# A change to a kernel

A Trainium2 kernel in Tile. Each change is traced through the code before it is run; then its result is given, and at the end why.

## The inputs

From the reference program:

~~~python
D_MODEL = 1024
BATCH = 1
SEQ = 512
DEPTH = 2
DEC_BATCH = 1
DEC_SEQ = 512
PAST_LEN = 128
GRID_W = 64
ROPE_THETA = 10000.0
EPS = 1e-6
NEG = -1e30
Q_BLOCK = 128
HEAD_DIM = 64
N_BRANCH = 4
BRANCH_W = 256
A_HEADS = 4
A_NOPE = 64
A_ROPE = 32
A_V = 64
A_Q_LORA = 256
A_KV_LORA = 128
A_IN = A_Q_LORA + A_KV_LORA + A_ROPE
B_HEADS = 4
B_KV = 2
B_IN = (B_HEADS + 2 * B_KV) * HEAD_DIM
C_HEADS = 4
C_KV = 2
C_WINDOW = 128
C_BLOCK = 128
C_IN = (C_HEADS + 2 * C_KV) * HEAD_DIM
D_HEADS = 4
D_KV = 2
D_GROUPS = ((128, 1), (512, 4), (2048, 16))
D_BLOCK = 64
D_GROUP_IN = (D_HEADS + 2 * D_KV) * HEAD_DIM
D_IN = len(D_GROUPS) * D_GROUP_IN
GATE_IN = N_BRANCH * BRANCH_W
MERGE_IN = N_BRANCH * D_MODEL
N_IN = A_IN + B_IN + C_IN + D_IN + GATE_IN + MERGE_IN
kernel_name = "hybrid_gated_parallel_encoder"
_drawn_inputs = setup_inputs
def setup_inputs(seed: int = 0) -> dict:
    key = jax.random.key(seed)
    ks = jax.random.split(key, 16)
    f = jnp.float32
    def gain(k, shape):
        return jnp.ones(shape, f) + 0.02 * jax.random.normal(k, shape, f)
    return {
        'x_prompt': jax.random.normal(ks[0], (BATCH, SEQ, D_MODEL), f),
        'x_sample': jax.random.normal(ks[1], (DEC_BATCH, DEC_SEQ, D_MODEL), f),
        'norm_in': gain(ks[2], (DEPTH, D_MODEL)),
        'w_in': jax.random.normal(ks[3], (DEPTH, D_MODEL, N_IN), f) * D_MODEL ** -0.5,
        'a_q_norm': gain(ks[4], (DEPTH, A_Q_LORA)),
        'w_q_up': jax.random.normal(ks[5], (DEPTH, A_Q_LORA, A_HEADS * (A_NOPE + A_ROPE)), f) * A_Q_LORA ** -0.5,
        'a_kv_norm': gain(ks[6], (DEPTH, A_KV_LORA)),
        'w_kv_up': jax.random.normal(ks[7], (DEPTH, A_KV_LORA, A_HEADS * (A_NOPE + A_V)), f) * A_KV_LORA ** -0.5,
        'b_q_norm': gain(ks[8], (DEPTH, HEAD_DIM)),
        'b_k_norm': gain(ks[9], (DEPTH, HEAD_DIM)),
        'c_sink': 0.5 * jax.random.normal(ks[10], (DEPTH, C_HEADS), f),
        'w_branch': jax.random.normal(ks[11], (DEPTH, N_BRANCH, BRANCH_W, D_MODEL), f) * BRANCH_W ** -0.5,
        'w_out': jax.random.normal(ks[12], (DEPTH, D_MODEL, D_MODEL), f) * D_MODEL ** -0.5,
        'final_norm': gain(ks[13], (D_MODEL,)),
    }
def setup_inputs(seed=0):
    import zlib
    import numpy as np
    out = dict(_drawn_inputs(seed))
    spreads = {}
    factors = {'norm_in': 8.0,
     'a_q_norm': 8.0,
     'a_kv_norm': 8.0,
     'b_q_norm': 8.0,
     'b_k_norm': 8.0,
     'c_sink': 8.0,
     'final_norm': 2.744}
    for name, (base, spread) in spreads.items():
        noise = np.random.default_rng([zlib.crc32(name.encode()), seed]).standard_normal(out[name].shape)
        drawn = base * np.exp(spread * noise) if base else spread * noise
        out[name] = __import__('jax').numpy.asarray(drawn.astype(out[name].dtype))
    for name, factor in factors.items():
        out[name] = (out[name] * factor).astype(out[name].dtype)
    return out
~~~

## The kernel

This version passes the check below. Parts that the changes do not touch are left out, as marked.

~~~python
import numpy as np
import concourse.bass as bass
import concourse.tile as tile
from concourse import bass_isa, mybir
from concourse._compat import with_exitstack
F32 = mybir.dt.float32
F32R = mybir.dt.float32r
AF = mybir.ActivationFunctionType
ALU = mybir.AluOpType
RED = bass_isa.ReduceOp
P = 128
T = 512
DM = 1024
NK = DM // P
DEPTH = 2
EPS = 1e-6
NEG = -1e30
SC_A = 96.0**-0.5
SC = 64.0**-0.5
T_D, T_A, T_B, T_C, T_Z, N_T = 0, 12, 15, 19, 23, 31
@with_exitstack
def trunk(ctx, tc, x0, x1, wp, wr, wu, wg, wb, wm, wo, vec, rope, msk, eye, y0, y1):
    nc = tc.nc
    sb = ctx.enter_context(tc.tile_pool(name="sb", bufs=1))
    pp = ctx.enter_context(tc.tile_pool(name="pp", bufs=1, space=bass.MemoryType.PSUM))
    dr = ctx.enter_context(tc.tile_pool(name="dr", bufs=1, space=bass.MemoryType.DRAM))
    mm, act = nc.tensor.matmul, nc.scalar.activation
    tt, stt = nc.vector.tensor_tensor, nc.vector.scalar_tensor_tensor
    ptt = nc.gpsimd.tensor_tensor
    uid = [0]
    share = [0, 0]
    def new(tag, shape, dt=F32, bufs=1):
        uid[0] += 1
        return sb.tile(shape, dt, tag=tag, name=f"{tag}_{uid[0]}", bufs=bufs)
    def bank(tag, bufs):
        uid[0] += 1
        return pp.tile([P, T], F32, tag=tag, name=f"{tag}_{uid[0]}", bufs=bufs)
    def pmm():
        return bank("mm", 4)
    def pss():
        return bank("ss", 2)
    def pso():
        return bank("so", 1)
    def pmi():
        return bank("mi", 1)
    def f(ap):
        return ap.bitcast(F32)
    ident = new("ident", [P, P])
    vecs = new("vecs", [P, vec.shape[1]])
    def vcol(l, j):
        c = l * 24 + j
        return vecs[:, c : c + 1]
    phalf = vecs[:, 59:60]
    ones = new("ones", [P, P])
    nc.vector.memset(ones, 1.0)
    heads = new("heads", [P, P])
    nc.vector.memset(heads, 0.0)
    for h in range(2):
        nc.vector.memset(heads[64 * h : 64 * h + 64, 64 * h : 64 * h + 64], 1.0)
    tabs = {}
    def load_tabs(names=None):
        for n, name in enumerate(("cos", "sin", "bcos", "bsin", "atab")):
            if name not in tabs and (names is None or name in names):
                tabs[name] = new(name, [P, T])
                nc.sync.dma_start(out=tabs[name], in_=rope[n])
        if names is not None:
            return
        nc.sync.dma_start(out=ident, in_=eye)
        tabs["band"] = new("band", [P, 384])
        nc.sync.dma_start(out=tabs["band"], in_=msk[:, 0:384])
        tabs["tri"] = new("tri", [P, 384])
        nc.sync.dma_start(out=tabs["tri"], in_=msk[:, 384:768])
        tabs["blk"] = new("blk", [P, P])
        nc.sync.dma_start(out=tabs["blk"], in_=msk[:, 768:896])
    def piece(src, n, into=None):
        raw = new("wr", [P, 640], F32, 3)
        nc.sync.dma_start(out=raw[:, :n], in_=src)
        if into is None:
            hi = new("wh", [P, 640], F32R, 4)
            lo = new("wl", [P, 640], F32R, 4)
        else:
            hi, lo = into[:, 0, :], into[:, 1, :]
        nc.scalar.copy(out=hi[:, :n], in_=raw[:, :n])
        share[1] += share[0]
        engine = tt if share[1] >= 6 else ptt
        share[1] %= 6
        engine(out=lo[:, :n], in0=raw[:, :n], in1=f(hi[:, :n]), op=ALU.subtract)
        return hi, lo
    def mm3(ps, wh, wl, xh, xl, first, last):
        mm(ps, wh, xh, start=first, stop=False)
        mm(ps, wh, xl, start=False, stop=False)
        mm(ps, wl, xh, start=False, stop=last)
    def project(ps, src, xn, extra=None, pieces=None, t=slice(0, T)):
        for h in range(2):
            wh, wl = pieces[h] if pieces else piece(src[h], src[h].shape[-1])
            for k in range(4):
                s = slice(k * P, (k + 1) * P)
                x = xn[4 * h + k]
                mm3(ps, wh[:, s], wl[:, s], x[:, 0, t], x[:, 1, t], h + k == 0, h * k == 3)
            if extra is not None:
                pb, yy = extra
                s = slice(4 * P, 5 * P)
                mm3(pb, wh[:, s], wl[:, s], yy[h][:, 0, :], yy[h][:, 1, :], h == 0, h == 1)
    def split(hi, lo, src):
        nc.scalar.copy(out=hi, in_=src)
        tt(out=lo, in0=src, in1=f(hi), op=ALU.subtract)
    def rstd(tiles, blocks, dim, tag="rs", pool=False, n=T):
        g = n // 32
        if pool:
            s = tiles[0]
            for t in tiles[1:]:
                tt(out=s, in0=s, in1=t, op=ALU.add)
            a = new("rs", [P, T], F32, 3)
            nc.gpsimd.partition_all_reduce(a[:, :n], s[:, :n], P, RED.add)
            inv = 1.0 / dim
        else:
            ps = pmi()
            for i, sq in enumerate(tiles):
                mm(ps[:, :n], blocks, sq[:, :n], start=i == 0, stop=i == len(tiles) - 1)
            a = new("rs", [P, T], F32, 3)
            act(out=a[:, :n], in_=ps[:, :n], func=AF.Copy, scale=1.0 / dim)
            inv = 1.0
        b = new("rs", [P, T], F32, 3)
        nc.vector.transpose(out=b[:, :n], in_=a[:, :n])
        ms = new("ms", [P, 16], F32, 2)
        nc.vector.tensor_scalar(out=ms[:, :g], in0=b[:, :n].rearrange("p (g j) -> p g j", j=32)[:, :, 0], scalar1=inv, scalar2=EPS, op0=ALU.mult, op1=ALU.add)
        rs = new("rstd", [P, 16], F32, 4)
        ptt(out=rs[:, :g], in0=ms[:, :g], in1=phalf.to_broadcast([P, g]), op=ALU.pow)
        a = new("rs", [P, T], F32, 3)
        nc.vector.tensor_copy(
            out=a[:, :n].rearrange("p (g j) -> p g j", j=32),
            in_=rs[:, :g].rearrange("p (g o) -> p g o", o=1).to_broadcast([P, g, 32]),
        )
        b = new(tag, [P, T], F32, {"rs": 3, "lr": 2}[tag])
        nc.vector.transpose(out=b[:, :n], in_=a[:, :n])
        return b
    def squares(acc, x, k, n=T, apart=False):
        if k == 0:
            acc = new("rx", [P, T], F32, 2)
            nc.scalar.square(out=acc[:, :n], in_=x)
            return acc
        sq = new("rs", [P, T], F32, 3)
        nc.scalar.square(out=sq[:, :n], in_=x)
        if apart:
            return [acc, sq]
        tt(out=acc[:, :n], in0=acc[:, :n], in1=sq[:, :n], op=ALU.add)
        return acc
    def rotary(ps, rows, cos, sin, g=None, gs=None):
        a, b = rows
        x = new("rx", [P, T], F32, 2)
        xs = new("rs", [P, T], F32, 3)
        if g is None:
            tt(out=x[a:b], in0=ps[a:b], in1=cos[a:b], op=ALU.mult)
# ... lines 154 to 162 left out
        tt(out=x[a:b], in0=x[a:b], in1=xs[a:b], op=ALU.add)
        return x
    def perm(ap, dil):
        if dil == 1:
            return ap
        return ap.rearrange("p (c i) -> p i c", c=dil)
    def nat(ap, dil):
        if dil == 1:
            return ap
        return ap.rearrange("p (i c) -> p i c", c=dil)
    def nat_c(ap, dil):
        return ap.rearrange("p (i c) -> p c i", c=dil)
    def pack_q(x, dil=1):
        q = new("qk", [P, 2, T], F32R, 8)
        for h in range(2):
            a = 64 * h
            o = 64 - a
            nc.scalar.copy(out=perm(q[a : a + 64, h, :], dil), in_=nat(x[a : a + 64], dil))
            tt(out=perm(q[o : o + 64, h, :], dil), in0=nat(x[a : a + 64], dil), in1=f(perm(q[a : a + 64, h, :], dil)), op=ALU.subtract)
        return q
    def pack_k(x, a, dil=1):
        k = new("qk", [P, 2, T], F32R, 8)
        own = 0 if a == 0 else 1
        src = nat(x[a : a + 64], dil)
        hi = perm(k[a : a + 64, own, :], dil)
        nc.scalar.copy(out=hi, in_=src)
        o = 64 - a
        nc.scalar.copy(out=perm(k[o : o + 64, 1 - own, :], dil), in_=src)
        tt(out=perm(k[o : o + 64, own, :], dil), in0=src, in1=f(hi), op=ALU.subtract)
        tt(out=perm(k[a : a + 64, 1 - own, :], dil), in0=src, in1=f(hi), op=ALU.subtract)
        return k
    def pack_v(ps):
        v = new("v", [P, 4, P], F32R, 4)
        split(v[:, :, 0:64], v[:, :, 64:128], ps)
        return v
    def flip(src, rows):
        ps = pmi()
        a, b = rows
        n = b - a
        for j in range(4):
            nc.tensor.transpose(ps[:, j * n : (j + 1) * n], src[a:b, j * P : (j + 1) * P], ident[a:b, a:b])
        return ps[:, : 4 * n].rearrange("p (j d) -> p j d", j=4)
    def head_norm(ps, x):
        sq = new("rs", [P, T], F32, 3)
        nc.scalar.square(out=sq, in_=ps)
        tt(out=x, in0=x, in1=rstd([sq], heads, 64), op=ALU.mult)
    def halves(w):
        n = w.shape[-1]
        hi = new("ph", [P, T], F32R, 6)
        lo = new("ph", [P, T], F32R, 6)
        split(hi[:, :n], lo[:, :n], w)
        return hi[:, :n], lo[:, :n]
    def top(t):
        m = new("mr", [P, T], F32, 4)
        nc.gpsimd.partition_all_reduce(m, t, P, RED.max)
        return m
    def total(t):
        s = new("mr", [P, T], F32, 4)
        nc.gpsimd.partition_all_reduce(s, t, P, RED.add)
        return s
    def finish(y, rows, o):
        a, b = rows
        u = new("u", [P, T], F32, 2)
        nc.scalar.copy(out=u[a:b], in_=o[64:128])
        tt(out=y[a:b], in0=o[0:64], in1=u[a:b], op=ALU.add)
    def gate(y, r0, r1, z, l):
        nc.scalar.copy(out=r0[64:128], in_=r1[64:128])
        nc.vector.reciprocal(out=r0, in_=r0)
        stt(out=r0, in0=z, scalar=0.5, in1=r0, op0=ALU.mult, op1=ALU.mult)
        tt(out=y, in0=y, in1=r0, op=ALU.mult)
        out = new("y", [P, 2, T], F32R, 3)
        split(out[:, 0, :], out[:, 1, :], y)
        return out
    def silu(ps):
        t = new("th", [P, T], F32, 2)
        act(out=t, in_=ps, func=AF.Tanh, scale=0.5)
        z = new("z", [P, T], F32, 2)
        stt(out=z, in0=t, scalar=1.0, in1=ps, op0=ALU.add, op1=ALU.mult)
        return z
    def dense_head(scores, v, scale):
        s = new("s", [P, 4 * T], F32, 2)
        for j in range(4):
            ps = pss()
            scores(ps, j)
            act(out=s[:, j * T : (j + 1) * T], in_=ps, func=AF.Copy, scale=scale)
        t = new("mr", [P, T], F32, 4)
        tt(out=t, in0=s[:, 0:T], in1=s[:, T : 2 * T], op=ALU.max)
        for j in (2, 3):
            tt(out=t, in0=t, in1=s[:, j * T : (j + 1) * T], op=ALU.max)
        m = top(t)
        for c in range(2):
            w = s[:, c * 2 * T : (c + 1) * 2 * T]
            w3 = w.rearrange("p (j q) -> p j q", j=2)
            tt(out=w3, in0=w3, in1=m.rearrange("p (o q) -> p o q", o=1).to_broadcast([P, 2, T]), op=ALU.subtract)
            act(out=w, in_=w, func=AF.Exp)
        o = pso()
        for j in range(4):
            w = s[:, j * T : (j + 1) * T]
            ph, pl = halves(w)
            mm(o, v[:, j, :], ph, start=j == 0, stop=False)
            mm(o, v[:, j, :], pl, start=False, stop=j == 3)
        t = new("mr", [P, T], F32, 4)
        ptt(out=t, in0=s[:, 0:T], in1=s[:, T : 2 * T], op=ALU.add)
        for j in (2, 3):
            ptt(out=t, in0=t, in1=s[:, j * T : (j + 1) * T], op=ALU.add)
        return o, total(t)
    def pair_scores(ps, k, ks, q):
        mm(ps, k[:, 0, ks], q, start=True, stop=False)
        mm(ps, k[:, 1, ks], q, start=False, stop=True)
    def dense_pair(q, k, v, z, l):
        y = new("yf", [P, T], F32, 1)
        rr = []
        for h in range(2):
            def scores(ps, j, h=h):
                pair_scores(ps, k, slice(j * P, (j + 1) * P), q[:, h, :])
            o, rs = dense_head(scores, v, SC)
            finish(y, (64 * h, 64 * h + 64), o)
            rr.append(rs)
        return gate(y, rr[0], rr[1], z, l)
    C_OFF = (0, 256, 640, 1024, 1280)
    C_Q = ((0, 256), (0, 384), (128, 512), (256, 512))
    C_M = ((128, 384), (0, 384), (0, 384), (0, 256))
    def window_pair(q, k, v, z, l, sink):
        ss = [new("s", [P, 4 * T], F32, 2) for _ in range(2)]
        for j in range(4):
            a, b = C_Q[j]
            ks = slice(j * P, (j + 1) * P)
            ma, mb = C_M[j]
            if b - a == 256:
                ps = pss()
                pair_scores(ps.rearrange("p (h q) -> p h q", h=2), k, ks, q[:, :, a:b])
                got = [ps[:, 0:256], ps[:, 256:512]]
            else:
                got = []
                for h in range(2):
                    ps = pss()
                    pair_scores(ps[:, : b - a], k, ks, q[:, h, a:b])
                    got.append(ps[:, : b - a])
            for h in range(2):
                stt(out=ss[h][:, C_OFF[j] : C_OFF[j + 1]], in0=got[h], scalar=SC, in1=tabs["tri"][:, ma:mb], op0=ALU.mult, op1=ALU.add)
        y = new("yf", [P, T], F32, 1)
        rr = []
        for h in range(2):
            s = ss[h]
            def fold(eng, op):
                t = new("mr", [P, T], F32, 4)
                eng(out=t[:, 0:256], in0=s[:, 0:256], in1=s[:, 256:512], op=op)
                eng(out=t[:, 256:512], in0=s[:, 1024:1280], in1=s[:, 768:1024], op=op)
                eng(out=t[:, 256:384], in0=t[:, 256:384], in1=s[:, 512:640], op=op)
                eng(out=t[:, 128:256], in0=t[:, 128:256], in1=s[:, 640:768], op=op)
                return t
            m = top(fold(tt, ALU.max))
            nc.vector.tensor_scalar(out=m, in0=m, scalar1=sink[h], scalar2=None, op0=ALU.max)
            for j in range(4):
                a, b = C_Q[j]
                w = s[:, C_OFF[j] : C_OFF[j + 1]]
                tt(out=w, in0=w, in1=m[:, a:b], op=ALU.subtract)
            for c in (0, 640):
                act(out=s[:, c : c + 640], in_=s[:, c : c + 640], func=AF.Exp)
            act(out=m, in_=m, func=AF.Exp, scale=-1.0, bias=sink[h])
            o = pso()
            for n, j in enumerate((1, 2, 0, 3)):
                a, b = C_Q[j]
                w = s[:, C_OFF[j] : C_OFF[j + 1]]
                ph, pl = halves(w)
                mm(o[:, a:b], v[:, j, :], ph, start=n == 0, stop=False, skip_group_check=True)
                mm(o[:, a:b], v[:, j, :], pl, start=False, stop=n == 3, skip_group_check=True)
            finish(y, (64 * h, 64 * h + 64), o)
            rs = total(fold(tt, ALU.add))
            tt(out=rs, in0=rs, in1=m, op=ALU.add)
            rr.append(rs)
        return gate(y, rr[0], rr[1], z, l)
    D_Q = ((0, 256), (256, 512), (64, 320), (192, 448))
    D_K = (0, 3, 1, 2)
    def dilated_pair(qs, ks_, vs, z, l):
        ss = [new("s", [P, 4 * T], F32, 2) for _ in range(2)]
        band, blk = tabs["band"], tabs["blk"]
        moff = (128, 0, 64, 64)
        for n in range(4):
            a, b = D_Q[n]
            j = D_K[n]
            ps = pss()
            pair_scores(ps.rearrange("p (h q) -> p h q", h=2), ks_[0], slice(j * P, (j + 1) * P), qs[0][:, :, a:b])
            for h in range(2):
                stt(out=ss[h][:, n * 256 : n * 256 + 256], in0=ps[:, h * 256 : h * 256 + 256], scalar=SC, in1=band[:, moff[n] : moff[n] + 256], op0=ALU.mult, op1=ALU.add)
        for gi in (1, 2):
            mask = (band[:, 128:256] if gi == 1 else blk).rearrange("p (o q) -> p o q", o=1).to_broadcast([P, 2, P])
            for half in range(2):
                ps = pss()
                for c in range(2):
                    sl = slice((half * 2 + c) * P, (half * 2 + c + 1) * P)
                    pair_scores(ps[:, c * 256 : c * 256 + 256].rearrange("p (h q) -> p h q", h=2), ks_[gi], sl, qs[gi][:, :, sl])
                p4 = ps.rearrange("p (c h q) -> p c h q", c=2, h=2)
                base = 512 + gi * 512 + half * 256
                for h in range(2):
                    stt(out=ss[h][:, base : base + 256].rearrange("p (c q) -> p c q", c=2), in0=p4[:, :, h, :], scalar=SC, in1=mask, op0=ALU.mult, op1=ALU.add)
        rr, tots = [], []
        for h in range(2):
            s = ss[h]
            s4, s16 = s[:, 1024:1536], s[:, 1536:2048]
            def fold(eng, op):
                t = new("mr", [P, T], F32, 4)
                eng(out=nat(t, 4), in0=nat(s[:, 0:512], 4), in1=perm(s4, 4), op=op)
                eng(out=nat(t, 16), in0=nat(t, 16), in1=perm(s16, 16), op=op)
                eng(out=t[:, 64:320], in0=t[:, 64:320], in1=s[:, 512:768], op=op)
                eng(out=t[:, 192:448], in0=t[:, 192:448], in1=s[:, 768:1024], op=op)
                return t
            m = top(fold(tt, ALU.max))
            tt(out=s[:, 0:512], in0=s[:, 0:512], in1=m, op=ALU.subtract)
            tt(out=s[:, 512:768], in0=s[:, 512:768], in1=m[:, 64:320], op=ALU.subtract)
            tt(out=s[:, 768:1024], in0=s[:, 768:1024], in1=m[:, 192:448], op=ALU.subtract)
            act(out=s[:, 0:1024], in_=s[:, 0:1024], func=AF.Exp)
            for gi, dil in ((1, 4), (2, 16)):
                w = s[:, 512 + gi * 512 : 1024 + gi * 512]
                w3 = w.rearrange("p (c i) -> p c i", c=dil)
                tt(out=w3, in0=w3, in1=nat_c(m, dil), op=ALU.subtract)
            act(out=s[:, 1024:2048], in_=s[:, 1024:2048], func=AF.Exp)
            tots.append(fold(ptt, ALU.add))
        acc = []
        for h in range(2):
            s = ss[h]
            o = pso()
            for n, jj in enumerate((0, 1, 2, 3)):
                a, b = D_Q[jj]
                if jj % 2 == 0:
                    ph, pl = halves(s[:, jj * 256 : jj * 256 + 512])
                pc = (jj % 2) * 256
                mm(o[:, a:b], vs[0][:, D_K[jj], :], ph[:, pc : pc + 256], start=n == 0, stop=False, skip_group_check=True)
                mm(o[:, a:b], vs[0][:, D_K[jj], :], pl[:, pc : pc + 256], start=False, stop=n == 3, skip_group_check=True)
            ac = new("u", [P, T], F32, 2)
            nc.scalar.copy(out=ac, in_=o)
            acc.append(ac)
        for gi, dil in ((1, 4), (2, 16)):
            for half in range(2):
# ... lines 397 to 401 left out
                for h in range(2):
                    w = ss[h][:, base : base + 256].rearrange("p (c q) -> p c q", c=2)
                    nc.scalar.copy(out=ph4[:, :, h, :], in_=w)
                    tt(out=pl4[:, :, h, :], in0=w, in1=f(ph4[:, :, h, :]), op=ALU.subtract)
                o = pso()
                for c in range(2):
                    sl = slice(c * 256, c * 256 + 256)
                    mm(o[:, sl], vs[gi][:, half * 2 + c, :], ph[:, sl], start=True, stop=False)
                    mm(o[:, sl], vs[gi][:, half * 2 + c, :], pl[:, sl], start=False, stop=True)
                for h in range(2):
                    if gi == 1:
                        ov = o.rearrange("p (c h q) -> p c h q", c=2, h=2)[:, :, h, :]
                        av = nat_c(acc[h], 4)[:, half * 2 : half * 2 + 2, :]
                        tt(out=av, in0=ov, in1=av, op=ALU.add)
                    else:
                        for c in range(2):
                            ov = o[:, c * 256 + h * 128 : c * 256 + h * 128 + 128].rearrange("p (c i) -> p c i", c=4)
                            b0 = (half * 2 + c) * 4
                            av = nat_c(acc[h], 16)[:, b0 : b0 + 4, :]
                            tt(out=av, in0=ov, in1=av, op=ALU.add)
        y = new("yf", [P, T], F32, 1)
        for h in range(2):
            d = 64 * h
            nc.scalar.copy(out=y[d : d + 64], in_=acc[h][64:128] if h == 0 else acc[h][0:64])
            tt(out=y[d : d + 64], in0=y[d : d + 64], in1=acc[h][d : d + 64], op=ALU.add)
            rr.append(total(tots[h]))
        return gate(y, rr[0], rr[1], z, l)
    saved = [None, None]
    def load(l, q_, xin, yout):
        src = xin if l == 0 else saved[q_]
        xt = []
        for h in range(2):
            xl = new("s", [P, 4 * T], F32, 2)
            nc.scalar.dma_start(out=xl.rearrange("p (k t) -> p k t", k=4), in_=src[:, 4 * h : 4 * h + 4, :])
            xt += [xl[:, k * T : (k + 1) * T] for k in range(4)]
        return xt
    def normalise(l, xt, bc, both):
        xn = []
        for k in range(NK):
            t = xt[k]
            stt(out=t, in0=t, scalar=vcol(l, k), in1=bc, op0=ALU.mult, op1=ALU.mult)
            x = new(f"xn{k}", [P, 2, T], F32R)
            nc.scalar.copy(out=x[:, 0, :], in_=t)
            (ptt if both and k % 2 else tt)(out=x[:, 1, :], in0=t, in1=f(x[:, 0, :]), op=ALU.subtract)
            xn.append(x)
        return xn
    def prepare(l, *args):
        xt = load(l, *args)
        acc = None
        for k in range(NK):
            acc = squares(acc, xt[k], k)
        return normalise(l, xt, rstd([acc], ones, DM, pool=True), False)
    def begin(xin):
        nc.scalar.dma_start(out=vecs, in_=vec)
        warm = new("ms", [P, 16], F32, 2)
        act(out=warm, in_=ones[:, 0:16], func=AF.Exp)
        src = wp[0, T_D + 6 * 1]
        early = [new("s", [P, 4 * T], F32, 2) for _ in range(2)]
        xt = [early[k // 4][:, (k % 4) * T : (k % 4 + 1) * T] for k in range(NK)]
        xg, pieces, acc = [], [], None
        for k in range(NK):
            nc.sync.dma_start(out=xt[k], in_=xin[:, k, :])
            if k % 4 == 0:
                pieces.append(piece(src[k // 4], 512))
            x = new("qk", [P, 2, T], F32R, 8)
            act(out=x[:, 0, :], in_=xt[k], func=AF.Copy, scale=vcol(0, k))
            stt(out=x[:, 1, :], in0=xt[k], scalar=vcol(0, k), in1=f(x[:, 0, :]), op0=ALU.mult, op1=ALU.subtract)
            xg.append(x)
            acc = squares(acc, xt[k], k)
        load_tabs(("cos", "sin"))
        bc = rstd([acc], ones, DM, "lr")
        ct, st = new("u", [P, T], F32, 2), new("u", [P, T], F32, 2)
        xn = normalise(0, xt, bc, True)
        ptt(out=ct, in0=tabs["cos"], in1=bc, op=ALU.mult)
        ptt(out=st, in0=tabs["sin"], in1=bc, op=ALU.mult)
        return xn, (xg, pieces, ct, st, bc)
    def layer(l, q_, xin, last_out, xn, ahead, early=None):
        def ptile(n, x=xn, pieces=None):
            ps = pmm()
            project(ps, wp[l, n], x, pieces=pieces)
            return ps
        def zpair(i, g):
            return silu(ptile(T_Z + 2 * i + g))
# ... lines 485 to 517 left out
        def proj_pairs(base, ct, st, norms=None):
            out_q = []
            for g in range(2):
# ... lines 521 to 523 left out
                else:
                    x = rotary(ps, (0, P), ct, st, norms[0], norms[1])
                    head_norm(ps, x)
                out_q.append(pack_q(x))
            ps = ptile(base + 2)
            if norms is None:
                x = rotary(ps, (0, P), ct, st)
            else:
                x = rotary(ps, (0, P), ct, st, norms[2], norms[3])
                head_norm(ps, x)
            ks = [pack_k(x, 0), pack_k(x, 64)]
            ps = ptile(base + 3)
            vt = new("rs", [P, T], F32, 3)
            nc.scalar.copy(out=vt, in_=ps)
            vp = flip(vt, (0, P))
            vs = [pack_v(vp[:, :, 64 * g : 64 * g + 64]) for g in range(2)]
            return out_q, ks, vs
        def latents():
            lat, sqs = [], []
            for j in range(3):
                ps = ptile(T_A + j)
                t = new("qk", [P, 2, T], F32R, 8)
                g = vcol(l, 8 + j)
                act(out=t[:, 0, :], in_=ps, func=AF.Copy, scale=g)
                stt(out=t[:, 1, :], in0=ps, scalar=g, in1=f(t[:, 0, :]), op0=ALU.mult, op1=ALU.subtract)
                sq = new("rs", [P, T], F32, 3)
                nc.scalar.square(out=sq, in_=ps)
                lat.append(t)
                sqs.append(sq)
                if j == 1:
                    rq = rstd(sqs, ones, 256, "lr", pool=True)
            rkv = rstd(sqs[2:], ones, 128, "lr", pool=True)
            raw = new("wr", [P, 640], F32, 3)
            nc.sync.dma_start(out=raw[:, :512], in_=wr[l])
            pair = [new("wh", [P, 640], F32R, 4) for _ in range(2)]
            for c in range(2):
                w = pair[c][:, :512].rearrange("p (k n c) -> p k n c", k=4, n=2)
                r = raw[:, 256 * c : 256 * c + 256].rearrange("p (k c) -> p k c", k=4)
                nc.scalar.copy(out=w[:, :, 0, :], in_=r)
                ptt(out=w[:, :, 1, :], in0=r, in1=f(w[:, :, 0, :]), op=ALU.subtract)
            ps = pmm()
            for k in range(NK):
                for c in range(2):
                    mm(ps, pair[k // 4][:, (k % 4) * P : (k % 4) * P + P], xn[k][:, c, :], start=k + c == 0, stop=k * c == NK - 1)
            x = new("rx", [P, T], F32, 2)
            xs = new("rs", [P, T], F32, 3)
            nc.scalar.copy(out=xs[0:64], in_=ps[64:128])
            tt(out=xs[0:64], in0=xs[0:64], in1=ps[0:64], op=ALU.add)
            tt(out=x[64:96], in0=xs[0:32], in1=tabs["atab"][0:32], op=ALU.mult)
            tt(out=xs[64:96], in0=xs[32:64], in1=tabs["atab"][32:64], op=ALU.mult)
            tt(out=x[64:96], in0=x[64:96], in1=xs[64:96], op=ALU.add)
            kr = new("qk", [P, 2, T], F32R, 8)
            split(kr[64:96, 0, :], kr[64:96, 1, :], x[64:96])
            return lat, kr, rq, rkv
        def up(h, lat, kr, rq, rkv):
            wh, wl = piece(wu[l, h], 384)
            ps = pmm()
            for k in range(2):
                s = slice(k * P, (k + 1) * P)
                mm3(ps, wh[:, s], wl[:, s], lat[k][:, 0, :], lat[k][:, 1, :], k == 0, k == 1)
            x = new("rx", [P, T], F32, 2)
            xs = new("rs", [P, T], F32, 3)
            tt(out=x, in0=ps, in1=rq, op=ALU.mult)
            tt(out=xs[64:96], in0=x[96:128], in1=tabs["atab"][96:128], op=ALU.mult)
            tt(out=x[64:96], in0=x[64:96], in1=tabs["atab"][64:96], op=ALU.mult)
            tt(out=x[64:96], in0=x[64:96], in1=xs[64:96], op=ALU.add)
            q = new("qk", [P, 2, T], F32R, 8)
            split(q[0:96, 0, :], q[0:96, 1, :], x[0:96])
            ps = pmm()
            mm3(ps, wh[:, 256:384], wl[:, 256:384], lat[2][:, 0, :], lat[2][:, 1, :], True, True)
            x = new("rx", [P, T], F32, 2)
            tt(out=x, in0=ps, in1=rkv, op=ALU.mult)
            k = new("qk", [P, 2, T], F32R, 8)
            split(k[0:64, 0, :], k[0:64, 1, :], x[0:64])
            nc.scalar.copy(out=k[64:96, :, :], in_=f(kr[64:96, :, :]))
            v = pack_v(flip(x, (64, 128)))
            return q, k, v
        def latent_pair(g, lat, z):
            y = new("yf", [P, T], F32, 1)
            rr = []
            for h in range(2):
                q, k, v = up(2 * g + h, *lat)
                def scores(ps, j, q=q, k=k):
                    s = slice(j * P, (j + 1) * P)
                    mm3(ps, k[0:96, 0, s], k[0:96, 1, s], q[0:96, 0, :], q[0:96, 1, :], True, True)
                o, rs = dense_head(scores, v, SC_A)
                finish(y, (64 * h, 64 * h + 64), o)
                rr.append(rs)
            return gate(y, rr[0], rr[1], z, l)
        def merge(i, yy, a=0, b=NK):
            for m in range(a, b):
                ps, pb = pmm(), pmm()
                project(ps, wm[l, i, m], xn, (pb, yy))
                th = new("th", [P, T], F32, 2)
                act(out=th, in_=ps, func=AF.Tanh, scale=0.5)
                stt(out=th, in0=th, scalar=1.0, in1=pb, op0=ALU.add, op1=ALU.mult)
                tt(out=merged[m], in0=merged[m], in1=th, op=ALU.add)
        def G(a, b):
            for m in range(a, b):
                ps = pmm()
                project(ps, wg[l, m], xn)
                merged[m] = new(f"mg{m}", [P, T], F32)
                act(out=merged[m], in_=ps, func=AF.Tanh, scale=0.5)
        def BR(a, b):
            yy = [st["D", 0], st["D", 1]]
            for m in range(a, b, 2):
                wh, wl = piece(wb[l, m // 2], 512)
                for c in range(2):
                    pb = pmm()
                    for k in range(2):
                        s = slice((2 * c + k) * P, (2 * c + k + 1) * P)
                        mm3(pb, wh[:, s], wl[:, s], yy[k][:, 0, :], yy[k][:, 1, :], k == 0, k == 1)
                    x = merged[m + c]
                    stt(out=x, in0=x, scalar=1.0, in1=pb, op0=ALU.add, op1=ALU.mult)
        st = {}
        def D(g):
            d = proj_d(g)
            st["D", g] = dilated_pair(*d, zpair(3, g), l)
        def LAT():
            st["lat"] = latents()
        def A(g):
            st["A", g] = latent_pair(g, st["lat"], zpair(0, g))
        def PB():
            st["b"] = proj_pairs(T_B, tabs["bcos"], tabs["bsin"], [vcol(l, j) for j in (11, 12, 13, 14)])
        def B(g):
            q, k, v = st["b"]
            st["B", g] = dense_pair(q[g], k[g], v[g], zpair(1, g), l)
        def PC():
            st["c"] = proj_pairs(T_C, tabs["cos"], tabs["sin"])
        def C(g):
            q, k, v = st["c"]
            st["C", g] = window_pair(q[g], k[g], v[g], zpair(2, g), l, [vcol(l, 16 + 2 * g), vcol(l, 17 + 2 * g)])
        def M(n, a, b):
            merge("ABC".index(n), [st[n, 0], st[n, 1]], a, b)
# ... lines 658 to 694 left out
        if l < DEPTH - 1:
            saved[q_] = dr.tile([P, NK, T], F32, tag=f"x{q_}", name=f"x{q_}")
        last = l == DEPTH - 1
        n = T // 2 if last and q_ == 1 else T
        res = [new(f"mg{m}", [P, T], F32) for m in range(NK)]
        kept = {}
        for c in range(0, T, n):
            t = slice(c, c + n)
            acc = None
            for i, m in enumerate(range(NK) if c == 0 else (6, 7, 2, 3, 4, 5, 0, 1)):
                old = new("u", [P, T], F32, 2)
                nc.scalar.dma_start(out=old[:, :n], in_=old_x[:, m, t])
                ps = pmm()
                share[0] = 0 if n == T else (6, 0)[c > 0]
                if n < T and m not in kept:
                    kept[m] = []
                    for h in range(2):
                        into = new(f"xn{(2 * m + h) % 8}", [P, 2, T], F32R) if c == 0 and 2 <= m < 6 else None
                        kept[m].append(piece(wo[l, m, h], 512, into))
                project(ps[:, :n], wo[l, m], ms, pieces=kept.get(m), t=t)
                if m < 2:
                    kept.pop(m, None)
                x = res[m][:, t]
                tt(out=x, in0=ps[:, :n], in1=old[:, :n], op=ALU.add)
                if last:
                    acc = squares(acc, x, i, n, apart=c > 0 and i == NK - 1)
                    act(out=x, in_=x, func=AF.Copy, scale=vecs[:, 48 + m : 49 + m])
                else:
                    nc.sync.dma_start(out=saved[q_][:, m, :], in_=x)
            if last:
                bc = rstd(acc if type(acc) is list else [acc], ones, DM, pool=(c == 0), n=n)
                for k in range(NK):
                    x = res[k][:, t]
                    (ptt if k % 3 == 2 else tt)(out=x, in0=x, in1=bc[:, :n], op=ALU.mult)
                    (nc.sync if k % 2 else nc.scalar).dma_start(out=last_out[:, k, t], in_=x)
        return nxt
    passes = [(l, q_, x, y) for l in range(DEPTH) for q_, x, y in ((0, x0, y0), (1, x1, y1))]
    xn, early = begin(x0)
    for n, args in enumerate(passes):
        def ahead(n=n):
            return prepare(*passes[n + 1]) if n + 1 < len(passes) else None
        xn = layer(*args, xn, ahead, early)
        early = None
def _constants():
    f32 = np.float32
    pos = np.arange(T, dtype=f32)
    def tab(p, half):
        fr = np.power(f32(10000.0), (-np.arange(half, dtype=f32) * f32(2.0) / f32(2 * half)).astype(f32)).astype(f32)
        ang = (fr[:, None] * p[None, :]).astype(f32)
        return np.cos(ang.astype(np.float64)).astype(f32), np.sin(ang.astype(np.float64)).astype(f32)
# ... lines 745 to 749 left out
    cc, sc = tab(cols, 16)
    bc, bs = np.concatenate([cr, cc]), np.concatenate([sr, sc])
    bcos = np.concatenate([bc, bc, bc, bc])
    bsin = np.concatenate([-bs, bs, -bs, bs])
    ca, sa = tab(pos, 16)
# ... lines 755 to 767 left out
    tiles = []
# ... lines 769 to 783 left out
def _axial():
    h = np.arange(16)
    return np.concatenate([h, 32 + h, 16 + h, 48 + h])
def _tiles(w, n):
    kk = w.shape[0] // P // 2
    return w.reshape(2, kk, P, n, P).transpose(3, 0, 2, 1, 4).reshape(n, 2, P, kk * P)
def kernel(x_prompt, x_sample, norm_in, w_in, a_q_norm, w_q_up, a_kv_norm, w_kv_up,
# ... lines 791 to 801 left out
    def packed(x):
        return con(x[0].T.reshape(NK, P, T).transpose(1, 0, 2))
# ... lines 804 to 822 left out
    for l in range(DEPTH):
# ... lines 824 to 827 left out
        for j, g in enumerate((b_q_norm[l], b_k_norm[l])):
            v[:, 11 + 2 * j] = np.tile(g[ax], 2)
            v[:, 12 + 2 * j] = np.tile(g[ax][sw], 2)
# ... lines 831 to 839 left out
    args = [nc.dram_tensor(k, a.shape, mybir.dt.from_np(a.dtype), kind="ExternalInput").ap() for k, a in arrays.items()]
    outs = [nc.dram_tensor(n, (P, NK, T), F32, kind="ExternalOutput").ap() for n in ("y0", "y1")]
# ... lines 842 to 844 left out
    def unpacked(n):
        return con(np.asarray(got[n]).reshape(P, NK, T).transpose(2, 1, 0).reshape(1, T, DM))
    return unpacked("y0"), unpacked("y1")
~~~

## The check

Each version is built for the chip and then run in the instruction-level simulator with its race detector on. The run must end, and the outputs must be finite and agree with the reference within bounds. A version can fail by a data race, a semaphore race, a deadlock, NaN or inf, wrong values, a read of memory that it has not written, or a refusal by the build. The simulator fills memory that was never written with NaN and refuses most reads of bytes that still belong to an earlier tile. Tile gives a tile its slot at its first write; tiles of one tag take their slots in the order in which the code first writes them, while other ready work may be reordered; a deadlock over slots is found when the kernel is built. The race detector takes semaphore waits and drains, with what follows from them, as order. Queue order serves between TensorE's matmuls and transposes, except in the row-tile case below; on another engine it does not order a compute instruction's write after an earlier compute instruction's read, whatever the distance. It also counts as data races, when nothing orders them, two engines on one PSUM bank and 32-partition quadrant, reads included; two matmuls from different row tiles of one tiling mode into one bank and quadrant; and two Pool instructions in which different Q7 cores both read or both write the same 16 partitions, the cores being counted from each operand's start partition. A wait on an engine's compute instruction covers its earlier compute instructions. Most reads of SBUF or PSUM bytes last written under another tensor's name are refused, padding included.

## Change 1, to the kernel above

~~~diff
--- before.py
+++ after.py
@@ -1,13 +1,12 @@
 import numpy as np
 import concourse.bass as bass
 import concourse.tile as tile
-from concourse import bass_isa, mybir
+from concourse import mybir
 from concourse._compat import with_exitstack
 F32 = mybir.dt.float32
 F32R = mybir.dt.float32r
 AF = mybir.ActivationFunctionType
 ALU = mybir.AluOpType
-RED = bass_isa.ReduceOp
 P = 128
 T = 512
 DM = 1024
@@ -36,13 +35,13 @@
         uid[0] += 1
         return pp.tile([P, T], F32, tag=tag, name=f"{tag}_{uid[0]}", bufs=bufs)
     def pmm():
-        return bank("mm", 4)
+        return bank("mm", 3)
     def pss():
         return bank("ss", 2)
     def pso():
         return bank("so", 1)
     def pmi():
-        return bank("mi", 1)
+        return bank("mi", 2)
     def f(ap):
         return ap.bitcast(F32)
     ident = new("ident", [P, P])
@@ -57,6 +56,10 @@
     nc.vector.memset(heads, 0.0)
     for h in range(2):
         nc.vector.memset(heads[64 * h : 64 * h + 64, 64 * h : 64 * h + 64], 1.0)
+    sides = new("sides", [P, 2, P])
+    nc.vector.memset(sides, 0.0)
+    for h in range(2):
+        nc.vector.memset(sides[:, h, 64 * h : 64 * h + 64], 1.0)
     tabs = {}
     def load_tabs(names=None):
         for n, name in enumerate(("cos", "sin", "bcos", "bsin", "atab")):
@@ -104,22 +107,14 @@
     def split(hi, lo, src):
         nc.scalar.copy(out=hi, in_=src)
         tt(out=lo, in0=src, in1=f(hi), op=ALU.subtract)
-    def rstd(tiles, blocks, dim, tag="rs", pool=False, n=T):
+    def rstd(tiles, blocks, dim, tag="rs", n=T):
         g = n // 32
-        if pool:
-            s = tiles[0]
-            for t in tiles[1:]:
-                tt(out=s, in0=s, in1=t, op=ALU.add)
-            a = new("rs", [P, T], F32, 3)
-            nc.gpsimd.partition_all_reduce(a[:, :n], s[:, :n], P, RED.add)
-            inv = 1.0 / dim
-        else:
-            ps = pmi()
-            for i, sq in enumerate(tiles):
-                mm(ps[:, :n], blocks, sq[:, :n], start=i == 0, stop=i == len(tiles) - 1)
-            a = new("rs", [P, T], F32, 3)
-            act(out=a[:, :n], in_=ps[:, :n], func=AF.Copy, scale=1.0 / dim)
-            inv = 1.0
+        ps = pmi()
+        for i, sq in enumerate(tiles):
+            mm(ps[:, :n], blocks, sq[:, :n], start=i == 0, stop=i == len(tiles) - 1)
+        a = new("rs", [P, T], F32, 3)
+        act(out=a[:, :n], in_=ps[:, :n], func=AF.Copy, scale=1.0 / dim)
+        inv = 1.0
         b = new("rs", [P, T], F32, 3)
         nc.vector.transpose(out=b[:, :n], in_=a[:, :n])
         ms = new("ms", [P, 16], F32, 2)
@@ -213,21 +208,38 @@
         split(hi[:, :n], lo[:, :n], w)
         return hi[:, :n], lo[:, :n]
     def top(t):
+        ps = pmi()
+        for j in range(4):
+            nc.tensor.transpose(ps[:, j * P : (j + 1) * P], t[:, j * P : (j + 1) * P], ident)
+        mx = new("mx", [P, 4], F32, 2)
+        nc.vector.tensor_reduce(out=mx, in_=ps.rearrange("p (j k) -> p j k", j=4), op=ALU.max, axis=mybir.AxisListType.X)
+        dg = new("mr", [P, T], F32, 4)
+        tt(
+            out=dg.rearrange("p (j k) -> p j k", j=4),
+            in0=ident.rearrange("p (o k) -> p o k", o=1).to_broadcast([P, 4, P]),
+            in1=mx.rearrange("p (j o) -> p j o", o=1).to_broadcast([P, 4, P]),
+            op=ALU.mult,
+        )
+        ps = pmi()
+        mm(ps, ones, dg, start=True, stop=True)
+        return ps
+    def kept(ps):
         m = new("mr", [P, T], F32, 4)
-        nc.gpsimd.partition_all_reduce(m, t, P, RED.max)
+        nc.scalar.copy(out=m, in_=ps)
         return m
-    def total(t):
-        s = new("mr", [P, T], F32, 4)
-        nc.gpsimd.partition_all_reduce(s, t, P, RED.add)
-        return s
+    def total(t0, t1):
+        ps = pmi()
+        mm(ps, sides[:, 0, :], t0, start=True, stop=False)
+        mm(ps, sides[:, 1, :], t1, start=False, stop=True)
+        return ps
     def finish(y, rows, o):
         a, b = rows
         u = new("u", [P, T], F32, 2)
         nc.scalar.copy(out=u[a:b], in_=o[64:128])
         tt(out=y[a:b], in0=o[0:64], in1=u[a:b], op=ALU.add)
-    def gate(y, r0, r1, z, l):
-        nc.scalar.copy(out=r0[64:128], in_=r1[64:128])
-        nc.vector.reciprocal(out=r0, in_=r0)
+    def gate(y, sums, z, l):
+        r0 = new("mr", [P, T], F32, 4)
+        nc.vector.reciprocal(out=r0, in_=sums)
         stt(out=r0, in0=z, scalar=0.5, in1=r0, op0=ALU.mult, op1=ALU.mult)
         tt(out=y, in0=y, in1=r0, op=ALU.mult)
         out = new("y", [P, 2, T], F32R, 3)
@@ -249,7 +261,7 @@
         tt(out=t, in0=s[:, 0:T], in1=s[:, T : 2 * T], op=ALU.max)
         for j in (2, 3):
             tt(out=t, in0=t, in1=s[:, j * T : (j + 1) * T], op=ALU.max)
-        m = top(t)
+        m = kept(top(t))
         for c in range(2):
             w = s[:, c * 2 * T : (c + 1) * 2 * T]
             w3 = w.rearrange("p (j q) -> p j q", j=2)
@@ -265,7 +277,7 @@
         ptt(out=t, in0=s[:, 0:T], in1=s[:, T : 2 * T], op=ALU.add)
         for j in (2, 3):
             ptt(out=t, in0=t, in1=s[:, j * T : (j + 1) * T], op=ALU.add)
-        return o, total(t)
+        return o, t
     def pair_scores(ps, k, ks, q):
         mm(ps, k[:, 0, ks], q, start=True, stop=False)
         mm(ps, k[:, 1, ks], q, start=False, stop=True)
@@ -278,7 +290,7 @@
             o, rs = dense_head(scores, v, SC)
             finish(y, (64 * h, 64 * h + 64), o)
             rr.append(rs)
-        return gate(y, rr[0], rr[1], z, l)
+        return gate(y, total(*rr), z, l)
     C_OFF = (0, 256, 640, 1024, 1280)
     C_Q = ((0, 256), (0, 384), (128, 512), (256, 512))
     C_M = ((128, 384), (0, 384), (0, 384), (0, 256))
@@ -311,8 +323,9 @@
                 eng(out=t[:, 256:384], in0=t[:, 256:384], in1=s[:, 512:640], op=op)
                 eng(out=t[:, 128:256], in0=t[:, 128:256], in1=s[:, 640:768], op=op)
                 return t
-            m = top(fold(tt, ALU.max))
-            nc.vector.tensor_scalar(out=m, in0=m, scalar1=sink[h], scalar2=None, op0=ALU.max)
+            ps = top(fold(tt, ALU.max))
+            m = new("mr", [P, T], F32, 4)
+            nc.vector.tensor_scalar(out=m, in0=ps, scalar1=sink[h], scalar2=None, op0=ALU.max)
             for j in range(4):
                 a, b = C_Q[j]
                 w = s[:, C_OFF[j] : C_OFF[j + 1]]
@@ -328,10 +341,13 @@
                 mm(o[:, a:b], v[:, j, :], ph, start=n == 0, stop=False, skip_group_check=True)
                 mm(o[:, a:b], v[:, j, :], pl, start=False, stop=n == 3, skip_group_check=True)
             finish(y, (64 * h, 64 * h + 64), o)
-            rs = total(fold(tt, ALU.add))
-            tt(out=rs, in0=rs, in1=m, op=ALU.add)
-            rr.append(rs)
-        return gate(y, rr[0], rr[1], z, l)
+            rr.append((fold(ptt, ALU.add), m))
+        ps = total(rr[0][0], rr[1][0])
+        sums = rr[0][1]
+        for h in range(2):
+            c = slice(64 * h, 64 * h + 64)
+            tt(out=sums[c], in0=ps[c], in1=rr[h][1][c], op=ALU.add)
+        return gate(y, sums, z, l)
     D_Q = ((0, 256), (256, 512), (64, 320), (192, 448))
     D_K = (0, 3, 1, 2)
     def dilated_pair(qs, ks_, vs, z, l):
@@ -356,7 +372,7 @@
                 base = 512 + gi * 512 + half * 256
                 for h in range(2):
                     stt(out=ss[h][:, base : base + 256].rearrange("p (c q) -> p c q", c=2), in0=p4[:, :, h, :], scalar=SC, in1=mask, op0=ALU.mult, op1=ALU.add)
-        rr, tots = [], []
+        tots = []
         for h in range(2):
             s = ss[h]
             s4, s16 = s[:, 1024:1536], s[:, 1536:2048]
@@ -367,7 +383,7 @@
                 eng(out=t[:, 64:320], in0=t[:, 64:320], in1=s[:, 512:768], op=op)
                 eng(out=t[:, 192:448], in0=t[:, 192:448], in1=s[:, 768:1024], op=op)
                 return t
-            m = top(fold(tt, ALU.max))
+            m = kept(top(fold(tt, ALU.max)))
             tt(out=s[:, 0:512], in0=s[:, 0:512], in1=m, op=ALU.subtract)
             tt(out=s[:, 512:768], in0=s[:, 512:768], in1=m[:, 64:320], op=ALU.subtract)
             tt(out=s[:, 768:1024], in0=s[:, 768:1024], in1=m[:, 192:448], op=ALU.subtract)
@@ -424,8 +440,7 @@
             d = 64 * h
             nc.scalar.copy(out=y[d : d + 64], in_=acc[h][64:128] if h == 0 else acc[h][0:64])
             tt(out=y[d : d + 64], in0=y[d : d + 64], in1=acc[h][d : d + 64], op=ALU.add)
-            rr.append(total(tots[h]))
-        return gate(y, rr[0], rr[1], z, l)
+        return gate(y, total(*tots), z, l)
     saved = [None, None]
     def load(l, q_, xin, yout):
         src = xin if l == 0 else saved[q_]
@@ -450,7 +465,7 @@
         acc = None
         for k in range(NK):
             acc = squares(acc, xt[k], k)
-        return normalise(l, xt, rstd([acc], ones, DM, pool=True), False)
+        return normalise(l, xt, rstd([acc], ones, DM), False)
     def begin(xin):
         nc.scalar.dma_start(out=vecs, in_=vec)
         warm = new("ms", [P, 16], F32, 2)
@@ -551,8 +566,8 @@
                 lat.append(t)
                 sqs.append(sq)
                 if j == 1:
-                    rq = rstd(sqs, ones, 256, "lr", pool=True)
-            rkv = rstd(sqs[2:], ones, 128, "lr", pool=True)
+                    rq = rstd(sqs, ones, 256, "lr")
+            rkv = rstd(sqs[2:], ones, 128, "lr")
             raw = new("wr", [P, 640], F32, 3)
             nc.sync.dma_start(out=raw[:, :512], in_=wr[l])
             pair = [new("wh", [P, 640], F32R, 4) for _ in range(2)]
@@ -609,7 +624,7 @@
                 o, rs = dense_head(scores, v, SC_A)
                 finish(y, (64 * h, 64 * h + 64), o)
                 rr.append(rs)
-            return gate(y, rr[0], rr[1], z, l)
+            return gate(y, total(*rr), z, l)
         def merge(i, yy, a=0, b=NK):
             for m in range(a, b):
                 ps, pb = pmm(), pmm()
@@ -722,7 +737,7 @@
                 else:
                     nc.sync.dma_start(out=saved[q_][:, m, :], in_=x)
             if last:
-                bc = rstd(acc if type(acc) is list else [acc], ones, DM, pool=(c == 0), n=n)
+                bc = rstd(acc if type(acc) is list else [acc], ones, DM, n=n)
                 for k in range(NK):
                     x = res[k][:, t]
                     (ptt if k % 3 == 2 else tt)(out=x, in0=x, in1=bc[:, :n], op=ALU.mult)
~~~

### Trace

1. The diff, in order.
 - The `bass_isa` import and `RED` go.
 - Banks: `mm` 4 to 3, `mi` 1 to 2.
 - New SBUF tile `sides` [P, 2, P].
 - `rstd` loses its Pool branch and always sums by matmul into `pmi()`.
 - `top` becomes four transposes, a `tensor_reduce` into `mx` [P, 4] (2 slots), a diagonal `dg` (tag `mr`) and a ones matmul; it returns PSUM.
 - `kept` copies that into `mr`.
 - `total` takes two tiles and returns PSUM.
 - `gate` takes one `sums` and makes a new `mr` tile.
 - `dense_head`, `dense_pair`, `window_pair`, `dilated_pair`, `latent_pair`, `prepare`, `latents` and the last norm adopt these signatures.

2. PSUM banks: 3 + 2 + 1 + 2 = 8. Each tile is 512 fp32, which is 2 KiB, one bank. The Trainium skill's PSUM page gives eight banks, so this fits. `merge` holds `ps, pb`, `up` uses one at a time, and `G` and `BR` need one; three suffice there. `proj_d` is left out and not judged.

3. Does `top` compute a column maximum? `ps[q, j*128+k]` holds `t[k, j*128+q]`; the reduction gives `mx[q, j]`, the maximum over keys. `dg[k, j, kk]` is `ident[k, kk] * mx[k, j]`, and `mm(ps, ones, dg)` sums over partitions, so column `j*128+kk` holds `mx[kk, j]` in every row. For j = 0, kk = 0 that is `mx[0, 0]`; for j = 3, kk = 127 it is `mx[127, 3]`. Masked entries near -1e30 times zero are zero. The values are right.

4. Operands. `tensor_reduce` reads one PSUM tensor on VectorE; `dg` is built from SBUF; the reciprocal in the dense pairs reads one PSUM input; the window sum has PSUM `ps[c]` beside SBUF `rr[h][1][c]`. No instruction has two PSUM tensors, and no Pool instruction touches PSUM: `fold(ptt, ALU.add)` reads `s` and `t`, both SBUF, with all 128 partitions and therefore the same cores. The `ident` DMA precedes the `band` DMA inside the full `load_tabs()`, and `dilated_pair` needs `band`, so that call precedes the first `top`.

5. `total`: `sides[:, 0, 0:64]` and `sides[:, 1, 64:128]` are ones and the rest zero. Rows 0-63 get head 0's sum and rows 64-127 head 1's, the layout `gate` had built by copying. In the window, `sums` is head 0's `m`; rows 64-127 are overwritten with `ps` plus head 1's `m`, so both sinks are included.

6. Does `mr`, with 4 slots, deadlock in `window_pair`? Head 0 leaves `m0` and its sum `f0` live. Head 1 takes `t1` and `dg1`, making four. `m1` is written after the transposes have read `t1`, so that slot is free; `f1` takes `dg1`'s slot after the ones matmul. Live: `m0, f0, m1, f1`. The matmuls of `total` release `f0` and `f1`, and `r0` follows. A strict ring would fail here, but it would also have failed before, when `rs0` was held while a fourth later tile was written; slots come from whatever is free. No cycle.

7. `mi`, two banks: `top` takes one, then the second after `mx` is formed; the first is released by the reduce. `total` holds one until the reciprocal or the window adds. `latents` passes two `sqs` to matmuls, then `a` takes the third `rs` slot, and both squares are free before `b`. No cycle appears.

8. Name `kept`: the trunk function is called from `dense_head` and `dilated_pair`, both trunk-level. `kept = {}` is local to `layer`, whose calls to it are dictionary operations only. No clash.

9. SBUF space: the change adds 1024 bytes for `sides` and at least 32 for `mx`. Is there room? Bytes per partition, without padding, from printed lines:
 - `ident` 512, `ones` 512, `heads` 512, `vecs` at least 60 columns = 240: 1776.
 - Five tables 10240, `band` 1536, `tri` 1536, `blk` 512: 13824, running 15600.
 - `wr` 3 × 2560, `wh` 4 × 2560, `wl` 4 × 2560: 28160, running 43760.
 - `rs` 6144, `lr` 4096, `rx` 4096: running 58096.
 - `ms` 128, `rstd` 256: running 58480.
 - `qk` 8 × 4096 = 32768: running 91248.
 - `v` 8192, `ph` 12288, `mr` 8192: running 119920.
 - `u` 4096, `y` 12288, `th` 4096, `z` 4096: running 144496.
 - `s` 16384, `yf` 2048: running 162928.
 - `xn0` to `xn7` 32768, `mg0` to `mg7` 16384: running 212080.

10. The Trainium skill's SBUF page gives 224 KiB active per partition less 16 KiB of descriptor scratch, about 208 KiB, or 229376 − 16384 = 212992 bytes. The earlier version, at 212080, leaves 912 bytes, which agrees with its building. The new version needs at least 212080 + 1024 + 32 = 213136, which is 144 bytes over. Padding of `ms`, `rstd`, `mx` or `vecs`, or any tag in left-out lines, only raises that.

11. Can anything removed give the space back? `heads` stays, used by `head_norm`; `ones` stays; no tag loses a slot or a size. The removed all-reduces wrote into `mr` and `rs`, whose slot counts are unchanged. All tags are in one pool `sb` open for the whole kernel, so no region is reused across tags. The freed `mm` bank is PSUM and does not help.

12. Weighing: arithmetic, bank count, slot order and operand legality close. The one finding is the space total, over by 144 bytes at the most lenient count and met when the pool is laid out, before any simulation. The doubt is that the limit is stated as approximate and the margin is small. The forecast is that the build refuses the kernel for lack of SBUF space.

Verdict before the run: the build refuses it (chance of passing: 17 in 100).

### Result

The version was refused by the build.

~~~text
ValueError: Not enough space for pool "sb" with 208.1875 kb per partition, max_allocated=0 in MemoryType.SB. There was 207.8740234375 kb per partition left
  Pool allocated at kernel.py:23
  line 858, in kernel: trunk(tc, *args, *outs)
~~~

## Trying a fix

Steps 9 and 10 found this: pool "sb" asks 208.1875 KB, 213184 bytes, against 207.8740234375 KB, 212863 left. The repair must free 321 bytes. `ones` and `sides` repeat columns; one 256-column tile can serve both and frees 512 without touching any buffer count.

~~~diff
--- before.py
+++ after.py
@@ -51,14 +51,13 @@
         return vecs[:, c : c + 1]
     phalf = vecs[:, 59:60]
-    ones = new("ones", [P, P])
-    nc.vector.memset(ones, 1.0)
+    strip = new("ones", [P, 2 * P])
+    nc.vector.memset(strip, 0.0)
+    nc.vector.memset(strip[:, 64:192], 1.0)
+    ones = strip[:, 64:192]
     heads = new("heads", [P, P])
     nc.vector.memset(heads, 0.0)
     for h in range(2):
         nc.vector.memset(heads[64 * h : 64 * h + 64, 64 * h : 64 * h + 64], 1.0)
-    sides = new("sides", [P, 2, P])
-    nc.vector.memset(sides, 0.0)
-    for h in range(2):
-        nc.vector.memset(sides[:, h, 64 * h : 64 * h + 64], 1.0)
+    sides = (strip[:, 128:256], strip[:, 0:128])
     tabs = {}
     def load_tabs(names=None):
@@ -230,6 +229,6 @@
     def total(t0, t1):
         ps = pmi()
-        mm(ps, sides[:, 0, :], t0, start=True, stop=False)
-        mm(ps, sides[:, 1, :], t1, start=False, stop=True)
+        mm(ps, sides[0], t0, start=True, stop=False)
+        mm(ps, sides[1], t1, start=False, stop=True)
         return ps
     def finish(y, rows, o):
~~~

The strip holds 64 zero, 128 one and 64 zero columns, so its three views equal the old matrices. The request becomes 212672 bytes, 191 below what is left. Matmul shapes and flags stay as they were. The remaining risk is a fault that the refusal hid, such as a slot deadlock with three `mm` banks in the left-out `proj_d`, or a race; the printed lines show none. Chance of passing: 77 in 100.

The patched version passed the check.

The pass confirms that the pool fits and that no slot deadlock, race or wrong value lay behind the refusal; the version was not run on a chip. The patch cures the fault by sharing columns. It adds no synchronisation by hand and keeps the whole change. The mention of `proj_d` rested on left-out lines; the pass settles it for this check.

## Why change 1 failed

The deciding rule is arithmetic: every tag of `sb` holds its slots for the whole kernel, and their padded sum must fit what is left of a partition. Before the change, 767 spare bytes protected these lines. `sides` and the two padded slots of `mx` add 1088, and no other tag of the pool shrinks.

On a chip. The build refuses this version, so no program exists and nothing reaches a chip.

The trace in hindsight. The forecast was right, by the right cause: steps 9 and 10 decided it, and the sum of 212080 in step 9 recounts correctly from the printed tiles.

Step 10 is false in its margins. "leaves 912 bytes": the earlier pool takes 212096 with `vecs` rounded up, and the limit is 129 bytes lower than assumed, so 767 were left. "144 bytes over": the shortfall is 321, since rounding of `vecs` and `mx` adds 48 to the sum and the lower limit takes another 129. Step 12 repeats the false 144; even its most lenient count, 213136, is 273 over.

Step 4 assumes that `dilated_pair` makes the first call of `top`. `dense_head` calls `top` too and needs no `band`, and the order of the calls is in left-out lines. The slot orders of steps 6 and 7 stand unchanged in the patched version, whose pass settles them for the check.

To carry over. When a change adds a tag, a slot or a larger tile to a nearly full SBUF pool, add up every tag in bytes, slots times size with the 32-byte rounding, against the space left. Where the new tile is a constant, see whether a slice of an existing one can serve.
